# A change to a kernel

A Trainium2 kernel in raw Bass. Each change is traced through the code before it is run; then its result is given, and at the end why.

## The inputs

From the reference program:

~~~python
D_MODEL = 1024
BATCH = 1
SEQ = 128
DEPTH = 2
DEC_BATCH = 1
DEC_SEQ = 512
PAST_LEN = 128
GRID_W = 64
Q_BLOCK = 128
EPS = 1e-6
ROPE_THETA = 10000.0
N_MLA = (DEPTH + 1) // 2
N_GQA = DEPTH // 2
MLA_HEADS = 16
MLA_NOPE = 64
MLA_ROPE = 32
MLA_V = 64
Q_LORA = 384
KV_LORA = 256
KV_DIM = KV_LORA + MLA_ROPE
MLA_SCALE = 1.0 / math.sqrt(MLA_NOPE + MLA_ROPE)
GQA_HEADS = 16
GQA_KV_HEADS = 4
GQA_GROUP = GQA_HEADS // GQA_KV_HEADS
GQA_HEAD_DIM = 64
GQA_SCALE = 1.0 / math.sqrt(GQA_HEAD_DIM)
N_GROUPS = 4
EXPERTS_PER_GROUP = 4
N_EXPERTS = N_GROUPS * EXPERTS_PER_GROUP
TOP_K = 2
EXPERT_FF = 256
kernel_name = "hybrid_mla_gqa_hmoe_diffusion_step"
_drawn_inputs = setup_inputs
def setup_inputs(seed: int = 0) -> dict:
    key = jax.random.key(seed)
    ks = iter(jax.random.split(key, 40))
    f32 = jnp.float32
    D = D_MODEL
    def nrm(shape, scale):
        return scale * jax.random.normal(next(ks), shape, f32)
    def gain(shape):
        return 1.0 + 0.05 * jax.random.normal(next(ks), shape, f32)
    return {
        "x_prompt": nrm((BATCH, SEQ, D), 1.0),
        "x_sample": nrm((DEC_BATCH, DEC_SEQ, D), 1.0),
        "cache_mla": nrm((DEC_BATCH, N_MLA, PAST_LEN, KV_DIM), 1.0),
        "cache_gqa": nrm((DEC_BATCH, N_GQA, PAST_LEN, 2, GQA_KV_HEADS, GQA_HEAD_DIM), 1.0),
        "c": nrm((DEC_BATCH, D), 1.0),
        "c_ctx": nrm((D,), 1.0),
        "ada_w": nrm((DEPTH, D, 6 * D), 0.5 * D ** -0.5),
        "ada_b": nrm((DEPTH, 6 * D), 0.01),
        "norm_mix": gain((DEPTH, D)),
        "norm_ffn": gain((DEPTH, D)),
        "mla_w_dq": nrm((N_MLA, D, Q_LORA), D ** -0.5),
        "mla_q_norm": gain((N_MLA, Q_LORA)),
        "mla_w_uq": nrm((N_MLA, Q_LORA, MLA_HEADS * (MLA_NOPE + MLA_ROPE)), Q_LORA ** -0.5),
        "mla_w_dkv": nrm((N_MLA, D, KV_DIM), D ** -0.5),
        "mla_kv_norm": gain((N_MLA, KV_LORA)),
        "mla_w_uk": nrm((N_MLA, KV_LORA, MLA_HEADS, MLA_NOPE), KV_LORA ** -0.5),
        "mla_w_uv": nrm((N_MLA, KV_LORA, MLA_HEADS, MLA_V), KV_LORA ** -0.5),
        "mla_w_o": nrm((N_MLA, MLA_HEADS * MLA_V, D), (MLA_HEADS * MLA_V) ** -0.5),
        "gqa_w_qkv": nrm((N_GQA, D, (GQA_HEADS + 2 * GQA_KV_HEADS) * GQA_HEAD_DIM), D ** -0.5),
        "gqa_q_norm": gain((N_GQA, GQA_HEAD_DIM)),
        "gqa_k_norm": gain((N_GQA, GQA_HEAD_DIM)),
        "gqa_w_o": nrm((N_GQA, GQA_HEADS * GQA_HEAD_DIM, D), (GQA_HEADS * GQA_HEAD_DIM) ** -0.5),
        "moe_w_group": nrm((DEPTH, D, N_GROUPS), D ** -0.5),
        "moe_b_group": nrm((DEPTH, N_GROUPS), 0.01),
        "moe_w_expert": nrm((DEPTH, D, N_EXPERTS), D ** -0.5),
        "moe_b_expert": nrm((DEPTH, N_EXPERTS), 0.01),
        "moe_w_gate": nrm((DEPTH, N_EXPERTS, D, EXPERT_FF), D ** -0.5),
        "moe_w_up": nrm((DEPTH, N_EXPERTS, D, EXPERT_FF), D ** -0.5),
        "moe_w_down": nrm((DEPTH, N_EXPERTS, EXPERT_FF, D), EXPERT_FF ** -0.5),
        "final_norm": gain((D,)),
    }
def setup_inputs(seed=0):
    import zlib
    import numpy as np
    out = dict(_drawn_inputs(seed))
    spreads = {}
    factors = {'cache_mla': 4.451,
     'cache_gqa': 5.08,
     'ada_b': 3.662,
     'mla_q_norm': 8.0,
     'gqa_q_norm': 8.0,
     'moe_b_group': 5.744,
     'moe_b_expert': 8.0}
    for name, (base, spread) in spreads.items():
        noise = np.random.default_rng([zlib.crc32(name.encode()), seed]).standard_normal(out[name].shape)
        drawn = base * np.exp(spread * noise) if base else spread * noise
        out[name] = __import__('jax').numpy.asarray(drawn.astype(out[name].dtype))
    for name, factor in factors.items():
        out[name] = (out[name] * factor).astype(out[name].dtype)
    return out
~~~

## The kernel

This version passes the check below. Parts that the changes do not touch are left out, as marked.

~~~python
from contextlib import ExitStack
import numpy as np
import concourse.bass as bass
from concourse import mybir
F32 = mybir.dt.float32
I32 = mybir.dt.int32
ALU = mybir.AluOpType
ACT = mybir.ActivationFunctionType
AX = mybir.AxisListType
ds = bass.ds
P = 128
D = 1024
KD = D // P
NTILE = 5
LAT = NTILE - 1
NKEYT = 6
KEYS = NKEYT * P
LKEYS = 5 * P
EPS = 1e-6
HEADS = 16
PAIR = HEADS // 2
NOPE, ROPE, VD = 64, 32, 64
QD = NOPE + ROPE
QL, KVL = 384, 256
KV = KVL + ROPE
KVH, HD = 4, 64
NG, EPG = 4, 4
NE = NG * EPG
# ... lines 29 to 33 left out
OVER = SLOT_TILES - NE
# ... lines 35 to 38 left out
BANK = 512
# ... lines 40 to 58 left out
ADA_SLOT = (0, 1, 2, 3, 5, 6, 4, 0, 1, 2, 3, 4, 0, 1, 2, 0, 1)
PART_ROWS = ((0, 2 * KD), (2 * KD, 6 * KD))
KCH, QCH = KEYS // 2, TOK // 2
MAKES = ("k", "k", "q", "q", "q", "q")
# ... lines 63 to 68 stand in the diff
ROUNDS = (SLOT_TILES - RING_N - 1) // RING_N
LOOPED = RING_N * ROUNDS
MASKED = -3.0e38
C_ID, C_PS, C_ONE = 0, P, P + 4
C_TRI, C_CM = C_ONE + P, C_ONE + 2 * P
C_SM = C_CM + LAT * ROPE
C_CG = C_SM + LAT * ROPE
C_SG = C_CG + LAT * HD
C_CQ = C_SG + LAT * HD
C_R4 = C_CQ + TOK
C_TI = C_R4 + NG
# ... lines 80 to 87 left out
C_END = C_IO + P
MODC = 4 * KD
STATS = {"mix0": (0, 0), "ffn0": (1, 5), "mix1": (2, 10), "ffn1": (3, 13), "end": (4, 18)}
VB_COND, VB_QN, VB_BIAS, VB_GAIN, VB_END = 0, 16, 19, 35, 43
def bmid(ap, n):
    return ap.unsqueeze(1).broadcast_to([ap.shape[0], n, ap.shape[1]])
def blast(ap, n):
    return ap.unsqueeze(2).broadcast_to([ap.shape[0], ap.shape[1], n])
def split(ap, a):
    return ap.rearrange("p (a b) -> p a b", a=a)
# ... lines 98 to 111 left out
def program(nc, ctx, A, O):
    def sb(name, cols, dt=F32):
        return ctx.enter_context(nc.sbuf_tensor(name, [P, cols], dt))
# ... lines 115 to 117 left out
    def S(name, layer=None):
        key = name if layer is None else f"{name}_{layer}"
        if key not in sems:
            sems[key] = ctx.enter_context(nc.semaphore(key))
        return sems[key]
    const = sb("const", C_END)
    X = sb("X", NTILE * D)
# ... lines 125 to 129 left out
    qkn_row = sb("qkn_row", 2 * HD)
    rbias, rw = sb("rbias", 2 * NR), sb("rw", KD * RWC)
    ssq_half = sb("ssq_half", 1)
    ssq, rstd, st = sb("ssq", NTILE), sb("rstd", NTILE), sb("st", 2 * NTILE)
    hst, hsum, hinv = sb("hst", HEADS), sb("hsum", HEADS), sb("hinv", HEADS)
    pst = sb("pst", 3 * (HEADS + KVH))
# ... lines 136 to 138 left out
    ps = ctx.enter_context(nc.psum_tensor("ps", [P, 8 * BANK], F32))
# ... lines 140 to 142 left out
    ident, ones, tri = const[:, C_ID:C_ID + P], const[:, C_ONE:C_ONE + P], const[:, C_TRI:C_TRI + P]
    def bank(b, n=BANK, at=0):
        return ps[:, b * BANK + at:b * BANK + at + n]
    def ring(at, n):
        return arena[:, at:at + n]
    def ar(at, n):
        return arena[:, RING + at:RING + at + n]
    def xt(t):
        return X[:, t * D:(t + 1) * D]
    w_wo0, w_wo1, w_uq = ring(0, SLOT), ring(SLOT, SLOT), ring(SLOT, 6144)
    ada_slot = (ring(10240, KD * AW), ring(13312, KD * AW), ring(0, KD * AW), ring(3072, KD * AW), ring(6144, KD * AW),
                ar(6144, KD * AW), ar(9728, KD * P))
    gate_a = ar(17664, 2 * D)
    y_rows = ring(0, NTILE * D)
    w_dq, w_dkv, w_uk, w_uv = ar(0, KD * QL), ar(3072, KD * KV), ar(15232, 2 * D), ar(19008, 2 * D)
    m_key, m_ql, m_rope, kvn_row = ar(17280, NKEYT * KV), ar(25216, 2 * QL), ar(25984, 2 * ROPE), ar(9216, KVL)
    x_junk, m_junk = ar(10752, D), ar(5376, QL + KVL)
# ... lines 160 to 166 stand in the diff
    PT = ar(18560, 4 * LKEYS)
    W_PT = ((ar(18944, NB * QW), ar(18944 + NB * QW, NB * QW)), (ring(12288, NB * QW), ring(12288 + NB * QW, NB * QW)))
    W_PP = ring(12288 + 2 * NB * QW, 2 * P)
    oT = (ar(21120, PAIR * TOK), ar(21504, PAIR * TOK))
    mod_raw = (ar(26624, AW), ar(26624 + AW, AW))
    modg, zeros = ar(27392, ADA_G * P), ar(25216, D)
    vecb = modg[:, 0:P]
    e_h, e_hT, e_junk, e_r, e_row = ar(0, NTILE * D), ar(6144, 2 * D), ar(8192, D), ar(9216, 1024), ar(11776, 4 * D)
    e_LT, e_first = ar(10816, P), ar(10944, TOK)
    gate_m, norm_row = ar(11776, 2 * D), ar(13824, D)
    e_sil, e_hid, e_hidT = (ar(6144 + k * RING_N * FF, RING_N * FF) for k in range(3))
    e_xs, e_xsT, e_y = (ar(15872 + k * RING_N * D, RING_N * D) for k in range(3))
    gu_slot = (ring(2 * SLOT, SLOT), ring(3 * SLOT, SLOT), ring(0, SLOT))
    dn_slot = (ring(SLOT, HALF_SLOT), ring(SLOT + HALF_SLOT, HALF_SLOT), ar(25088, HALF_SLOT))
    e_g = [ar(2 * D * b, 2 * D) for b in range(4)]
    w_pair = e_r[:, R_W:R_W + 2 * NTILE]
    def step(s):
        m, r = divmod(s, PER_PAIR)
        it, odd = divmod(r, 2)
        return m, it, 2 * m + odd, P if it == 0 else LKEYS
# ... lines 187 to 190 left out
    def pt_out(l, s):
        m, it, h, keys = step(s)
# ... lines 193 to 196 left out
        half, at = divmod(it - 1, 2)
# ... lines 198 to 203 left out
        at = (s % 2) * 2 * BANK
# ... lines 205 to 208 left out
        half = LKEYS // 2
# ... lines 210 to 216 left out
    def oT_block(l, m, it, n=1):
        at = m * TOK + it * P
# ... lines 219 to 275 left out
    def _(sp):
# ... lines 277 to 364 left out
        load(S("uq_landed"), w_uq, A["mla_w_uq"], HEADS * P)
        sp.wait_ge(S("ada_made"), ADA_0 - 2)
        load(S("wo_landed", 0), w_wo0, A["mla_w_o"][0], BANK, 0)
# ... lines 368 to 370 left out
        load(S("wo_landed", 0), w_wo1, A["mla_w_o"][0], BANK, BANK)
        sp.wait_ge(S("ada_made"), ADA_ALL)
        R = experts(0)
        for b in range(3):
# ... lines 375 to 378 left out
            load(landed(name), slot_of(name), A["gqa_w_qkv"][0], BANK, b * BANK)
        for s in range(RING_N):
            free("dn", s, R)
        sp.wait_ge(S("projected"), NTILE + NTILE)
        load(S("wo_landed", 1), w_wo0, A["gqa_w_o"][0], BANK, 0)
        load(S("wo_landed", 1), w_wo1, A["gqa_w_o"][0], BANK, BANK)
        experts(1)
        for t in range(NTILE):
            sp.wait_ge(S("y_ready"), t + 1)
            dst = O[0][0] if t == 0 else O[1][0, (t - 1) * P:t * P, :]
            sp.dma_start(dst, y_rows[:, t * D:(t + 1) * D]).then_inc(S("results_stored"), 16)
# ... lines 390 to 395 stand in the diff
            pool.dma_start(dst, src).then_inc(S("late_inputs"), 16)
        pool.wait_ge(S("turned_out", 0), NKEYT)
        pool.memset(zeros, 0.0).then_inc(S("zero_made"), 1)
        pool.wait_ge(S("zero_made"), 1)
        for a in range(0, ROWS, KD * P):
            b = min(a + KD * P, ROWS)
            n = (b - a) // P
            pool.dma_start(slots[a:b, :].rearrange("(p r) n -> p r n", r=n), bmid(zeros, n)).then_inc(S("table_zeroed"), 16)
        pool.wait_ge(S("table_zeroed"), 16 * ZEROINGS)
        for l in range(2):
# ... lines 406 to 413 left out
            for t in range(NTILE):
                if t >= 4:
                    pool.wait_ge(S("combined", l), t - 3)
                for c in range(2):
                    pool.indirect_dma_start(
# ... lines 419 to 424 stand in the diff
            act.dma_start(dst, src).then_inc(S("first_inputs"), 16)
        act.dma_start(xt(0), A["x_prompt"][0]).then_inc(S("x_landed0"), 16)
        for dst, src in inputs:
# ... lines 428 to 430 left out
        def square(t, junk):
            act.activation(junk, xt(t), ACT.Square, accum_out=ssq[:, t:t + 1]).then_inc(S("squared"), 1)
            act.drain()
        def root(name, a, b, batch=0):
            n = STATS[name][1] + batch + 1
            act.wait_ge(S("mean"), n)
            act.activation(st[:, NTILE + a:NTILE + b], st[:, a:b], ACT.Sqrt).then_inc(S("root"), 1)
        def mod_out(j):
# ... lines 439 to 445 left out
            act.activation(raw, ada_bank(j), ACT.Copy).then_inc(S("ada_out"), 1)
# ... lines 447 to 471 left out
        def scale(l, t):
# ... lines 473 to 476 left out
            act.activation(a, a, ACT.Copy, scale=w_pair[:, t:t + 1]).then_inc(S("scaled"), 1)
        def heads(l, hook):
            g = l * STEPS
            for s in range(STEPS + 2):
                if s >= 2:
# ... lines 482 to 484 left out
                    m, it = step(j)[0:2]
                    if l == 0 and j >= 4:
                        act.wait_ge(S("pv_done"), (j - 4) // 2 + 1)
                    if l and m:
                        act.wait_ge(S("pv_done"), wide_done(m - 1, HALF[(it - 1) // 2] if it else CTX))
                    turned = ps[:, 4 * BANK:4 * BANK + keys]
                    act.activation(pt_out(l, j), split(turned, NB) if l and it else turned, ACT.Copy).then_inc(S("pt_ready"), 1)
                if s < STEPS:
                    keys = step(s)[3]
                    act.wait_ge(S("max_ready"), g + s + 1)
                    b = s % HEADS
                    act.activation(split(pbuf(l, s, keys), 2 if keys > P else 1), scores(s, keys), ACT.Exp, bias=hst[:, b:b + 1],
                                   accum_out=hsum[:, b:b + 1]).then_inc(S("exp_ready"), 1)
                    hook(l, *divmod(s, PER_PAIR))
        def key_out(m, c):
            act.wait_ge(S("made"), len(MAKES) * m + c + 1)
# ... lines 501 to 506 stand in the diff
                if r == at:
                    mod_out(j)
            if (m, r) == (0, 3):
# ... lines 510 to 523 left out
        def experts(l):
            def hT_out(t):
# ... lines 526 to 528 left out
                if t == LAT:
                    act.wait_ge(S("half_turned"), l + 1)
                    act.activation(hT[:, 0:BANK], bank(0), ACT.Copy).then_inc(S("half_hT"), 1)
                    act.wait_ge(S("h_turned"), NTILE * l + t + 1)
                    act.activation(hT[:, BANK:D], bank(1), ACT.Copy).then_inc(S("hT_out"), 1)
                else:
                    act.wait_ge(S("h_turned"), NTILE * l + t + 1)
                    act.activation(hT, ps[:, 0:D], ACT.Copy).then_inc(S("hT_out"), 1)
            def parts_out(t):
                act.wait_ge(S("logits_part"), NTILE * l + t + 1)
                act.activation(e_LT, bank(2, P), ACT.Copy).then_inc(S("parts_out"), 1)
# ... lines 540 to 544 left out
            for t in range(NTILE + 2):
# ... lines 546 to 552 left out
                if t == LAT:
# ... lines 554 to 556 left out
                    act.activation(e_junk[:, BANK:D], xt(LAT)[:, BANK:D], ACT.Square, accum_out=ssq[:, LAT:NTILE]).then_inc(S("squared"), 1)
                    act.drain()
# ... lines 559 to 561 left out
            act.activation(r_ex, r_sh, ACT.Exp).then_inc(S("r_exp"), 1)
# ... lines 563 to 565 left out
            if l == 0:
                act.dma_start(g_V[:, 0:NK], A["cache_gqa"][0, 0, :, 1].rearrange("t h d -> t (h d)")).then_inc(S("cache_landed"), 16)
# ... lines 568 to 571 left out
            def y_out(t, u, r, last=False):
# ... lines 573 to 575 left out
                act.activation(y, ps[:, 6 * BANK:8 * BANK], ACT.Copy).then_inc(S("y_out", l), 1)
# ... lines 577 to 581 left out
            act.activation(e_xsT[:, BANK:D], bank(5), ACT.Copy).then_inc(S("first_half"), 1)
            act.wait_ge(S("rows_scattered"), 32 * NTILE * l + 16 * 2 * NTILE)
            act.drain().then_inc(S("y_out", l), 1)
            for b in range(RING_N):
                act.drain().then_inc(S(f"y_stored{b}", l), 16)
# ... lines 587 to 606 left out
        def turned_m(t):
            j = t if t > 0 else 5 if t == 0 else 0
            act.wait_ge(S("turned", 0), t + 2)
            if t >= 0:
                for m in range(3):
                    act.activation(m_qlT[:, m * TOK + t * P:m * TOK + (t + 1) * P], bank(4, P, m * P), ACT.Identity,
                                   scale=colb[:, VB_QN + m:VB_QN + m + 1])
# ... lines 614 to 618 left out
        for t in range(NTILE):
            if t + 2 < NTILE:
                x_stats(t + 2)
            act.wait_ge(S("projected"), t + 1)
            act.activation(m_junk[:, 0:QL], bank(2, QL), ACT.Square, accum_out=pst[:, 0:1])
            act.activation(m_junk[:, QL:QL + KVL], bank(3, KVL), ACT.Square, accum_out=pst[:, 1:2]).then_inc(S("proj_squared", 0), 1)
            act.wait_ge(S("proj_mean", 0), t + 1)
            act.activation(pst[:, 4:6], pst[:, 2:4], ACT.Sqrt).then_inc(S("proj_root", 0), 1)
            if t == 0:
                act.wait_ge(S("proj_out", 0), 1)
# ... lines 629 to 635 left out
        def values_out(j):
            act.wait_ge(S("v_made"), j + 1)
            act.activation(m_V[:, j * D:(j + 1) * D], ps[:, 0:2 * BANK], ACT.Copy).then_inc(S("v_even"), 1)
# ... lines 639 to 647 left out
        scale(0, 0)
        scale(0, 1)
        square_g(0)
        root("mix1", 0, 1)
        scale(0, 2)
        square_g(1)
        root("mix1", 1, 2, 1)
        scale(0, 3)
        square_g(2)
        scale(0, 4)
        square_g(3)
        square_g(4)
        root("mix1", 2, NTILE, 2)
# ... lines 661 to 667 stand in the diff
                        act.activation(q_of, split(ps[odd * HD:(odd + 1) * HD, 5 * BANK:7 * BANK], 8), ACT.Copy, scale=SCALE[1])
            for half, at, n, start in g_keys_of(j):
# ... lines 670 to 685 stand in the diff
                act.wait_ge(S("proj_out", 1), 1)
                act.dma_start(O[3][0, 0, :, 1].rearrange("t h d -> t (h d)"), g_V[:, 5 * NK:6 * NK]).then_inc(S("state_stored", 1), 16)
            else:
# ... lines 689 to 695 stand in the diff
        act.dma_start(norm_row, A["final_norm"].unsqueeze(0).broadcast_to([P, D])).then_inc(S("final_landed"), 16)
        scale(1, 0)
        scale(1, 1)
        for t in range(NTILE):
            act.wait_ge(S("combined", 1), t + 1)
            square(t, e_junk)
            if t + 2 < NTILE:
                scale(1, t + 2)
            root("end", t, t + 1, t)
    @block.vector
    def _(dve):
        def settle():
            dve.drain()
        nc.vector.memset(ps[:, 5 * BANK:8 * BANK], 0.0).then_inc(S("parts_cleared"), 1)
        dve.wait_ge(S("cols_turned"), 1)
        nc.vector.tensor_copy(colb[:], bank(4, VB_END)).then_inc(S("cols_ready"), 1)
        def modulation(l, part):
# ... lines 713 to 718 left out
            nc.vector.tensor_reduce(m, modg[0:rows].rearrange("p (g n) -> p n g", g=ADA_G), AX.X, ALU.add)
            settle()
            nc.vector.tensor_tensor(m, m, mod_vec[0:rows, 0:P], ALU.add)
            settle()
            nc.vector.scalar_tensor_tensor(m, m, mod_vec[0:rows, 2 * P:2 * P + 1], mod_vec[0:rows, P:2 * P],
                                           ALU.add, ALU.mult).then_inc(S("mod_ready"), 1)
# ... lines 725 to 736 left out
        def row_stats(name, a, b, batch=0):
            phase, first = STATS[name]
            dve.wait_ge(S("squared"), NTILE * phase + b)
            nc.vector.tensor_scalar(st[:, a:b], ssq[:, a:b], 1.0 / D, EPS, ALU.mult, ALU.add).then_inc(S("mean"), 1)
# ... lines 741 to 747 left out
        def mod_cols(l, t):
            v = 0 if t == 0 else 1
            dve.wait_ge(S("n_turned"), NTILE * l + t + 1)
            if t >= 2:
                dve.wait_ge(S("projected"), NTILE * l + t - 1)
# ... lines 753 to 757 left out
        def rope(out0, out1, cs, sn):
            nc.vector.tensor_tensor(out0, cs[..., 0], sn[..., 1], ALU.subtract)
            return nc.vector.tensor_tensor(out1, sn[..., 0], cs[..., 1], ALU.add)
        def residual(l, it):
            dve.wait_ge(S("mixed"), NTILE * l + it + 1)
# ... lines 763 to 767 left out
            nc.vector.tensor_tensor(xt(it), xt(it), mix, ALU.add).then_inc(S("mix_out"), 1)
# ... lines 769 to 771 left out
        def latent_out(m):
            dve.wait_ge(S("pv_done"), m * NTILE + NTILE)
            nc.vector.tensor_copy(oT_block(0, m, 1, LAT), bank(6)).then_inc(S("oT_latent"), 1)
# ... lines 775 to 805 left out
        def query_out(m, i):
# ... lines 807 to 809 left out
            nc.vector.tensor_tensor(m_qT[:, at:at + QCH], bank(7, QCH), const[:, C_CQ + c * QCH:C_CQ + (c + 1) * QCH], ALU.mult)\
                .then_inc(S("made_out"), 1)
        def hook(l, m, r):
            if l == 0 and m + 1 < PAIR and r in MAKE_AT:
                i = MAKE_AT.index(r)
# ... lines 815 to 824 left out
            if l and m:
                if r == CTX_OUT - PER_PAIR:
                    prompt_out(l, m - 1)
# ... lines 828 to 833 stand in the diff
            if t == 0:
                dve.wait_ge(S("inputs"), 16 * len(inputs))
            if t == 1:
                dve.wait_ge(S("late_inputs"), 16 * len(late_inputs))
            dve.wait_ge(S("proj_squared", 0), t + 1)
            nc.vector.tensor_scalar(pst[:, 2:3], pst[:, 0:1], 1.0 / QL, EPS, ALU.mult, ALU.add)
            nc.vector.tensor_scalar(pst[:, 3:4], pst[:, 1:2], 1.0 / KVL, EPS, ALU.mult, ALU.add).then_inc(S("proj_mean", 0), 1)
            dve.wait_ge(S("proj_root", 0), t + 1)
            nc.vector.reciprocal(pst[:, 6:8], pst[:, 4:6])
            settle()
            if t >= 2:
                dve.wait_ge(S("turned", 0), t)
            j = t if t > 0 else 5
            key = m_key[:, j * KV:(j + 1) * KV]
            nc.vector.tensor_scalar(m_ql[:, (t % 2) * QL:(t % 2 + 1) * QL], bank(2, QL), pst[:, 6:7], None, ALU.mult)
            nc.vector.scalar_tensor_tensor(key[:, 0:KVL], bank(3, KVL), pst[:, 7:8], kvn_row, ALU.mult, ALU.mult)
            pe_ = bank(3, ROPE, KVL)
            if t == 0:
                nc.vector.tensor_copy(key[:, KVL:KV], pe_).then_inc(S("proj_out", 0), 1)
            else:
                cs, sn = m_rope[:, 0:ROPE], m_rope[:, ROPE:2 * ROPE]
                at = (t - 1) * ROPE
                nc.vector.tensor_tensor(cs, pe_, const[:, C_CM + at:C_CM + at + ROPE], ALU.mult)
                nc.vector.tensor_tensor(sn, pe_, const[:, C_SM + at:C_SM + at + ROPE], ALU.mult)
                settle()
# ... lines 859 to 892 stand in the diff
                    if l == 0:
                        row_stats("mix0", t + 2, t + 3, t + 2)
                    norm(l, t + 2)
# ... lines 896 to 905 left out
        def values_out(j):
            dve.wait_ge(S("v_made"), j + 1)
            nc.vector.tensor_copy(m_V[:, j * D:(j + 1) * D], ps[:, 2 * BANK:4 * BANK]).then_inc(S("v_odd"), 1)
# ... lines 909 to 938 left out
        def pick(l, t):
            lg, o, m = rt(T_LG, NR), rt(T_O, NR), rt(T_M, G5)
            dve.wait_ge(S("logits"), NTILE * l + t + 1)
            op(nc.vector.tensor_tensor(lg, bank(2, NR, P), rbias[:, l * NR:(l + 1) * NR], ALU.add)).then_inc(S("logits_in"), 1)
# ... lines 943 to 949 left out
            op(nc.vector.tensor_tensor(M, m12[:, 0:NE], m12[:, NE:], ALU.add)).then_inc(S("picked"), 1)
# ... lines 951 to 968 left out
        def choose_first(t):
            oh, rows = e_first[:, t * P:(t + 1) * P], const[:, C_IO:C_IO + P]
            op(nc.vector.tensor_scalar(oh, rows, rt(R_PL + 2 * t, 1), None, ALU.is_equal))
            op(nc.vector.scalar_tensor_tensor(oh, rows, rt(R_PL + 2 * t + 1, 1), oh, ALU.is_equal, ALU.add)).then_inc(S("first_chosen"), 1)
        def routing(l):
# ... lines 974 to 978 left out
            over, nt, cs, c2 = new(LAT * NE), new(NE), new(NE), new(NE)
# ... lines 980 to 991 left out
            index = const[:, C_TI:C_TI + OVER]
# ... lines 993 to 1019 left out
        def experts(l):
# ... lines 1021 to 1024 left out
            for t in range(LAT):
# ... lines 1026 to 1036 left out
                nc.vector.scalar_tensor_tensor(h, h, rstd[:, t:t + 1], e_row[:, (2 * v + 1) * D:(2 * v + 2) * D],
                                               ALU.mult, ALU.add).then_inc(S("h_ready"), 1)
            pick(l, LAT - 2)
            x, h, b = xt(LAT), e_h[:, LAT * D:NTILE * D], mix_bank(LAT)
            for half in range(2):
# ... lines 1042 to 1045 left out
                nc.vector.tensor_tensor(x[:, c], x[:, c], bank(b + half), ALU.add).then_inc(S("mix_out" if half else "half_out"), 1)
# ... lines 1047 to 1054 left out
            for half in range(2):
                c = slice(half * BANK, (half + 1) * BANK)
                nc.vector.scalar_tensor_tensor(h[:, c], h[:, c], rstd[:, LAT:NTILE], e_row[:, 3 * D:4 * D][:, c],
                                               ALU.mult, ALU.add).then_inc(S("h_ready") if half else S("half_h"), 1)
# ... lines 1059 to 1080 left out
            nc.vector.tensor_copy(e_xsT[:, 0:BANK], bank(4)).then_inc(S("xsT_ready", l), 1)
# ... lines 1082 to 1098 left out
        def combine(l, t):
# ... lines 1100 to 1104 left out
            nc.vector.scalar_tensor_tensor(a, b, w_pair[:, NTILE + t:NTILE + t + 1], a, ALU.mult, ALU.add)
            settle()
            nc.vector.tensor_tensor(a, a, gate_m[:, v * D:(v + 1) * D], ALU.mult)
            settle()
            nc.vector.tensor_tensor(xt(t), xt(t), a, ALU.add).then_inc(S("combined", l), 1)
        def final(t):
            row_stats("end", t, t + 1, t)
# ... lines 1112 to 1117 stand in the diff
        mod_cols(1, 0)
        combine(0, 1)
        row_stats("mix1", 1, 2, 1)
# ... lines 1121 to 1135 left out
    def _(pe):
        mm = nc.tensor.matmul
        def turn(out, in_, rows=P):
            return nc.tensor.transpose(out, in_, ident[0:rows, 0:rows])
        pe.wait_ge(S("first_inputs"), 16 * len(first_inputs))
        turn(bank(4, VB_END), vecb[0:VB_END], VB_END).then_inc(S("cols_turned"), 1)
# ... lines 1142 to 1152 left out
        def turn_mods(l):
            pe.wait_ge(S("mod_ready"), 2 * l)
            turn(bank(4 - l, MODC), modt[0:MODC, :], MODC).then_inc(S("mod_turned"), 1)
        def turn_tile(l, t):
# ... lines 1157 to 1159 left out
            for k in range(KD):
                last = turn(ps[:, k * P:(k + 1) * P], xn[l](t)[:, k * P:(k + 1) * P])
            last.then_inc(S("n_turned"), 1)
        def project(l, t, parts, out_sem):
            pe.wait_ge(S("hT_ready"), NTILE * l + t + 1)
# ... lines 1165 to 1170 stand in the diff
                for k in range(KD):
                    last = mm(bank(2 + b, cols), hT[l](t)[:, k * P:(k + 1) * P], w[:, k], start=k == 0, stop=k == KD - 1)
            last.then_inc(S("projected"), 1)
        def mix(l, it, part):
            if it == 0 and part == 0:
# ... lines 1176 to 1179 left out
            if it >= 2 and part == 0:
                pe.wait_ge(S("mix_out"), l * NTILE + it - 1)
            half, ks = part // 2, range(KD // 2 * (part % 2), KD // 2 * (part % 2 + 1))
            w = split((w_wo0, w_wo1)[half], KD)
            for k in ks:
                last = mm(bank(mix_bank(it) + half), oT_block(l, k, it), w[:, k], start=k == 0, stop=k == KD - 1)
            if part == 1 and it == LAT:
# ... lines 1187 to 1196 left out
        def heads(l, score, v_of, hook):
            g = l * STEPS
            def pair(p, half):
                m, it = divmod(p, NTILE)
# ... lines 1201 to 1266 left out
        def sum_parts(j):
            pe.wait_ge(S("ada_out"), j + 1)
            l, at, w = ADA_ITEMS[j]
            for a in range(0, w, P):
                k = (at + a) // P
                last = mm(bank(4, MODC)[:, k::2 * KD], mod_raw[j % 2][:, a:a + P], const[:, C_PS:C_PS + 2], start=True, stop=True)
# ... lines 1273 to 1280 left out
        def turn_keys_m(t):
            j = t if t > 0 else 5 if t == 0 else 0
            if t >= 0:
                pe.wait_ge(S("proj_out", 0), t + 1)
                pe.wait_ge(S("turned_out", 0), t + 1)
                for m in range(3):
                    turn(bank(4, P, m * P), m_ql[:, (t % 2) * QL + m * P:(t % 2) * QL + (m + 1) * P])
            key = m_key[:, j * KV:(j + 1) * KV]
# ... lines 1289 to 1302 stand in the diff
            for h in range(KVH):
                last = turn(ps[0:HD, 7 * BANK + h * P:7 * BANK + (h + 1) * P], k[:, h * HD:(h + 1) * HD])
            last.then_inc(S("turned", 1), 1)
        def projection(l, parts, turn_keys, out_sem):
# ... lines 1307 to 1309 left out
                pe.wait_ge(S("inputs"), 16 * len(inputs))
            turn_keys(-1)
            for t in range(NTILE):
# ... lines 1313 to 1319 stand in the diff
                        ada(j)
            turn_keys(NTILE - 1)
        projection(0, ((w_dq, QL, (S("dq_landed"), 32)), (w_dkv, KV, (S("dkv_landed"), 32))), turn_keys_m, S("proj_out", 0))
# ... lines 1323 to 1339 left out
        def values(j):
# ... lines 1341 to 1343 left out
            for n in range(2):
                for k in range(2):
                    last = mm(bank(2 * (j % 2) + n), m_ckvT[:, k * KEYS + j * P:k * KEYS + (j + 1) * P],
                              w[:, k, n * BANK:(n + 1) * BANK], start=k == 0, stop=k == 1)
            last.then_inc(S("v_made"), 1)
        for i in range(len(MAKES)):
            if i == 1:
                pe.wait_ge(S("turned_out", 0), NKEYT)
            if i == MAKES.index("q"):
# ... lines 1353 to 1358 left out
        def score_m(s):
            m, it, h, keys = step(s)
            if s == 0:
                pe.wait_ge(S("v_even"), NKEYT // 2)
                pe.wait_ge(S("v_odd"), NKEYT // 2)
# ... lines 1364 to 1367 left out
            at = (h % 4) * TOK + it * P
            for c in range(keys // w):
                k = (h % 4) * KEYS + first + c * w
# ... lines 1371 to 1376 stand in the diff
            for j, at in zip(ada_in(l, m), ADA_AT):
                if r == at:
                    spare_free(l, m, r)
                    ada(j)
        heads(0, score_m, lambda h, j: m_V[:, j * D + h * VD:j * D + (h + 1) * VD], hook)
        def experts(l):
            def turn_h(t):
                pe.wait_ge(*(S("half_h"), l + 1) if t == LAT else (S("h_ready"), NTILE * l + t + 1))
                if t:
                    pe.wait_ge(S("hT_out"), NTILE * l + t)
                for k in range(KD):
                    if t == LAT and k == KD // 2:
                        last.then_inc(S("half_turned"), 1)
                        pe.wait_ge(S("h_ready"), NTILE * l + NTILE)
                    last = turn(ps[:, k * P:(k + 1) * P], e_h[:, t * D + k * P:t * D + (k + 1) * P])
                last.then_inc(S("h_turned"), 1)
            def logits_part(t):
                pe.wait_ge(*(S("half_hT"), l + 1) if t == LAT else (S("hT_out"), NTILE * l + t + 1))
                if t:
                    pe.wait_ge(S("logits_in"), NTILE * l + t)
                for r in range(KD // ADA_G):
                    if t == LAT and r:
# ... lines 1399 to 1404 left out
            def logits(t):
                pe.wait_ge(S("parts_out"), NTILE * l + t + 1)
                mm(bank(2, NR, P), e_LT, const[:, C_SEL:C_SEL + NR], start=True, stop=True).then_inc(S("logits"), 1)
# ... lines 1408 to 1417 left out
            def feed_first(t, half):
                if t == 0 and half == 0:
                    pe.wait_ge(S("mix_out"), NTILE * l + LAT)
# ... lines 1421 to 1473 left out
            def down(t, u, more=0, less=0):
# ... lines 1475 to 1478 left out
                for n in range(2):
                    for k in range(2):
                        last = mm(bank(6 + n), e_hidT[:, nth(u, FF)][:, k * P:(k + 1) * P],
                                  w[:, k, n * BANK:(n + 1) * BANK], start=k == 0, stop=k == 1)
# ... lines 1483 to 1498 left out
        def of_slot(name):
            return slot_of((name, 1, 0)), BANK, (landed((name, 1, 0)), place[(name, 1, 0)][2])
        projection(1, (of_slot("qkv0"), of_slot("qkv1"), of_slot("qkv2")), turn_keys_g, S("proj_out", 1))
# ... lines 1502 to 1507 stand in the diff
                half = slice(HD * c, HD * (c + 1))
                last = mm(scores(s, keys)[:, c], g_qT[half, q:q + P], g_kT[half, at:at + w], start=True, stop=True)
            return last
        heads(1, score_g, lambda h, j: g_V[:, j * NK + (h // 4) * HD:j * NK + (h // 4 + 1) * HD], hook)
        experts(1)
def constants():
# ... lines 1514 to 1519 left out
    t = np.arange(LAT * P)
    row, col = (t // GRID_W).astype(np.float32), (t % GRID_W).astype(np.float32)
    for dim, at_c, at_s in ((ROPE, C_CM, C_SM), (HD, C_CG, C_SG)):
# ... lines 1523 to 1525 left out
        for f, at in ((np.cos, at_c), (np.sin, at_s)):
            v = np.repeat(f(ang).astype(np.float32), 2, axis=1).reshape(LAT, P, dim)
            c[:, at:at + LAT * dim] = v.transpose(1, 0, 2).reshape(P, LAT * dim)
    q = np.zeros((P, TOK), np.float32)
    q[0:QD] = SCALE[0]
    lanes = np.concatenate([c[:, at:at + LAT * ROPE].reshape(P, LAT, ROPE).transpose(2, 1, 0).reshape(ROPE, LAT * P)
                            for at in (C_CM, C_SM)])
    q[NOPE:QD, P:] = lanes[0:ROPE] * np.float32(SCALE[0])
    q[QD:P, P:] = lanes[ROPE:] * np.float32(SCALE[0]) * np.where(np.arange(ROPE) % 2, 1, -1).astype(np.float32)[:, None]
# ... lines 1535 to 1547 left out
def kernel(**inputs):
# ... lines 1549 to 1565 left out
    turned = uq[:, :, NOPE:].reshape(QL, HEADS, ROPE // 2, 2)[..., ::-1].reshape(QL, HEADS, ROPE)
# ... lines 1567 to 1578 left out
~~~

## The check

Each version is built for the chip and then run in the instruction-level simulator with its race detector on. The run must end, and the outputs must be finite and agree with the reference within bounds. A version can fail by a data race, a semaphore race, a deadlock, NaN or inf, wrong values, a read of memory that it has not written, or a refusal by the build. The simulator fills memory that was never written with NaN and refuses most reads of bytes that still belong to an earlier tile.

## Change 1, to the kernel above

~~~diff
--- before.py
+++ after.py
@@ -63,6 +63,7 @@
 MAKE_AT = (0, 1, 3, 6, 7, 8)
 ADA_AT = (2, 9)
 PROMPT_AT = 4
+Q_TURN_AT, Q_OUT_AT = 5, ((5, 6), (6, 7))
 NQ, NK = HEADS * HD, KVH * HD
 SCALE = (QD ** -0.5, HD ** -0.5)
 RING_N = 3
@@ -160,7 +161,16 @@
     m_V, m_kT, m_qT = ar(0, NKEYT * D), ar(6144, 4 * KEYS), ar(9216, 4 * TOK)
     m_ckvT, m_qlT = ar(11776, 2 * KEYS), ar(13312, 3 * TOK)
     g_qT, g_V, g_kT = ar(0, HEADS * TOK), ar(10240, NKEYT * NK), ar(15872, KVH * G_KEYS)
+    g_turn = ar(13824, 4 * LAT * HD)
     g_qk, g_a, g_b, g_cache = ar(17664, 2 * (NQ + NK)), ar(20224, NQ + NK), ar(21504, NQ + NK), ar(14848, NK)
+    g_last, g_last_a, g_last_b = (ar(22784 + k * (NQ + NK), NQ + NK) for k in range(3))
+    def qk_cols(t, a, b):
+        return g_last[:, a * HD:b * HD] if t == LAT else g_qk[:, (t % 2) * (NQ + NK) + a * HD:(t % 2) * (NQ + NK) + b * HD]
+    def last_query(half, odd):
+        return (split(g_qT[half * HD:(half + 1) * HD], HEADS)[:, odd::2, LAT * P:NTILE * P],
+                split(ps[odd * HD:(odd + 1) * HD, 6 * BANK:8 * BANK], 8))
+    def qk_work(t, i, a, b):
+        return ((g_a, g_b), (g_last_a, g_last_b))[t == LAT][i][:, a * HD:b * HD]
     xn = [lambda t, o=o: ar(o + (t % 2) * D, D) for o in (21120, 23040)]
     hT = [lambda t, o=o: ar(o + (2 + t % 2) * D, D) for o in (21120, 23040)]
     Pb = (ar(17280, 2 * LKEYS), ar(17664, 2 * LKEYS))
@@ -390,6 +400,18 @@
         sp.wait_ge(S("results_stored"), 16 * NTILE)
     @block.gpsimd
     def _(pool):
+        def turn_last_queries():
+            pool.wait_ge(S("last_scaled"), 1)
+            q = qk_cols(LAT, 0, HEADS)
+            work = [qk_work(LAT, i, 0, HEADS) for i in range(2)]
+            for i in range(2):
+                at = 2 * i * LAT * HD + (LAT - 1) * HD
+                nc.gpsimd.tensor_tensor(split(work[i], HEADS), split(q, HEADS), bmid(g_turn[:, at:at + HD], HEADS), ALU.mult)
+            pool.drain()
+            n = NQ // 2
+            out, cs, sn = split(q, n), split(work[0], n), split(work[1], n)
+            nc.gpsimd.tensor_tensor(out[..., 0], cs[..., 0], sn[..., 1], ALU.subtract)
+            nc.gpsimd.tensor_tensor(out[..., 1], sn[..., 0], cs[..., 1], ALU.add).then_inc(S("qk_ready"), 1)
         pool.memset(rw[:], 0.0).then_inc(S("router_cleared"), 1)
         pool.wait_ge(S("projected"), 1)
         for dst, src in late_inputs:
@@ -419,6 +441,8 @@
                         e_g[t % 4][:, c * D:(c + 1) * D], None, slots,
                         bass.IndirectOffsetOnAxis(ap=slot_i[:, 2 * t + c:2 * t + c + 1], axis=0))\
                         .then_inc(S(f"gathered{t % 4}"), 16)
+            if l == 0:
+                turn_last_queries()
     @block.scalar
     def _(act):
         for dst, src in first_inputs:
@@ -501,6 +525,11 @@
             at = (2 * m % 4) * KEYS + c * KCH
             act.activation(m_kT[0:NOPE, at:at + KCH], bank(7, KCH)[0:NOPE], ACT.Copy).then_inc(S("made_even"), 1)
         def hook(l, m, r):
+            if l and m == 0 and r in Q_OUT_AT[0]:
+                i = Q_OUT_AT[0].index(r)
+                act.wait_ge(S("turned", 1), NKEYT + 1)
+                out, in_ = last_query(i, 0)
+                act.activation(out, in_, ACT.Copy, scale=SCALE[1]).then_inc(S("last_queries"), 1)
             if l == 0 and m + 1 < PAIR and r < 2:
                 key_out(m + 1, r)
             for j, at in zip(ada_in(l, m), ADA_AT):
@@ -661,7 +690,7 @@
         def turned_g(t):
             j = t if t > 0 else 5 if t == 0 else 0
             act.wait_ge(S("turned", 1), t + 2)
-            if t >= 0:
+            if 0 <= t < LAT:
                 for half in range(2):
                     for odd in range(2):
                         q_of = split(g_qT[half * HD:(half + 1) * HD], HEADS)[:, odd::2, t * P:(t + 1) * P]
@@ -670,16 +699,26 @@
                 last = act.activation(split(g_kT[half * HD:(half + 1) * HD, :], KVH)[:, :, at:at + n],
                                       split(bank(7)[0:HD, :], KVH)[:, :, start:start + n], ACT.Copy)
             last.then_inc(S("turned_out", 1), 1)
+        def squares_g(t, a, b):
+            act.wait_ge(S("heads_out"), t + 1 + (t == LAT and a == 0))
+            act.activation(qk_work(t, 0, a, b), qk_cols(t, a, b), ACT.Square).then_inc(S("proj_squared", 1), 1)
+        def heads_out(t, a, b):
+            return act.activation(qk_cols(t, a, b), ps[:, 2 * BANK + a * HD:2 * BANK + b * HD], ACT.Copy)
+        def root_g(n, a, b):
+            act.wait_ge(S("proj_mean", 1), n)
+            act.activation(pst[:, 40 + a:40 + b], pst[:, 20 + a:20 + b], ACT.Sqrt).then_inc(S("proj_root", 1), 1)
         turned_g(-1)
-        for t in range(NTILE):
+        for t in range(LAT):
             act.wait_ge(S("projected"), NTILE + t + 1)
             if t >= 2:
                 act.wait_ge(S("turned", 1), t)
-            act.activation(g_qk[:, (t % 2) * (NQ + NK):(t % 2 + 1) * (NQ + NK)], ps[:, 2 * BANK:2 * BANK + NQ + NK], ACT.Copy)
+            heads_out(t, 0, HEADS + KVH).then_inc(S("heads_out"), 1)
             j = t if t > 0 else 5
             act.activation(g_V[:, j * NK:(j + 1) * NK], bank(4, NK, NK), ACT.Copy).then_inc(S("proj_out", 1), 1)
-            act.wait_ge(S("proj_mean", 1), t + 1)
-            act.activation(pst[:, 40:60], pst[:, 20:40], ACT.Sqrt).then_inc(S("proj_root", 1), 1)
+            if t:
+                act.wait_ge(S("qk_ready"), t)
+            squares_g(t, 0, HEADS + KVH)
+            root_g(t + 1, 0, HEADS + KVH)
             if t == 0:
                 act.wait_ge(S("qk_ready"), 1)
                 act.dma_start(O[3][0, 0, :, 0].rearrange("t h d -> t (h d)"), g_qk[:, NQ:NQ + NK]).then_inc(S("state_stored", 1), 16)
@@ -689,7 +728,17 @@
                 turned_g(t - 1)
                 if t == 1:
                     act.wait_ge(S("state_stored", 1), 32)
-        turned_g(NTILE - 1)
+        turned_g(LAT - 1)
+        act.wait_ge(S("projected"), 2 * NTILE)
+        heads_out(LAT, HEADS, HEADS + KVH).then_inc(S("heads_out"), 1)
+        squares_g(LAT, HEADS, HEADS + KVH)
+        heads_out(LAT, 0, HEADS).then_inc(S("heads_out"), 1)
+        act.activation(g_V[:, LAT * NK:(LAT + 1) * NK], bank(4, NK, NK), ACT.Copy).then_inc(S("proj_out", 1), 1)
+        root_g(NTILE, HEADS, HEADS + KVH)
+        squares_g(LAT, 0, HEADS)
+        turned_g(LAT)
+        root_g(NTILE + 1, 0, HEADS)
+        act.activation(ssq_half[:], tri[:, 0:1], ACT.Exp)
         act.wait_ge(S("turned_out", 1), NKEYT)
         heads(1, hook)
         experts(1)
@@ -828,6 +877,11 @@
                 for half in range(2):
                     if r == HALF_OUT[half] - PER_PAIR:
                         half_out(m - 1, half)
+            if l and m == 0 and r in Q_OUT_AT[1]:
+                i = Q_OUT_AT[1].index(r)
+                dve.wait_ge(S("turned", 1), NKEYT + 1)
+                out, in_ = last_query(i, 1)
+                nc.vector.tensor_scalar(out, in_, SCALE[1], None, ALU.mult).then_inc(S("last_queries"), 1)
             if (m, r) == (0, 7):
                 modulation(l, 1)
         def post_m(t):
@@ -859,34 +913,55 @@
                 out = split(key[:, KVL:KV], ROPE // 2)
                 rope(out[..., 0], out[..., 1], split(cs, ROPE // 2), split(sn, ROPE // 2)).then_inc(S("proj_out", 0), 1)
             settle()
+        W = NQ + NK
+        ALL_HEADS = HEADS + KVH
+        def turn_tables():
+            for i, at in enumerate((C_CG, C_SG)):
+                for k in range(2):
+                    nc.vector.tensor_tensor(split(g_turn[:, (2 * i + k) * LAT * HD:(2 * i + k + 1) * LAT * HD], LAT),
+                                            split(const[:, at:at + LAT * HD], LAT), bmid(qkn_row[:, k * HD:(k + 1) * HD], LAT), ALU.mult)
+        def scale_g(t, n, a, b):
+            qk = qk_cols(t, a, b)
+            dve.wait_ge(S("proj_squared", 1), n)
+            nc.vector.tensor_reduce(pst[:, a:b], split(qk_work(t, 0, a, b), b - a), AX.X, ALU.add)
+            settle()
+            nc.vector.tensor_scalar(pst[:, 20 + a:20 + b], pst[:, a:b], 1.0 / HD, EPS, ALU.mult, ALU.add).then_inc(S("proj_mean", 1), 1)
+            dve.wait_ge(S("proj_root", 1), n)
+            nc.vector.reciprocal(pst[:, a:b], pst[:, 40 + a:40 + b])
+            settle()
+            last = nc.vector.tensor_tensor(split(qk, b - a), split(qk, b - a), blast(pst[:, a:b], HD), ALU.mult)
+            settle()
+            return last
+        def times(t, i, a, b):
+            at = (2 * i + (a >= HEADS)) * LAT * HD + (t - 1) * HD
+            nc.vector.tensor_tensor(split(qk_work(t, i, a, b), b - a), split(qk_cols(t, a, b), b - a),
+                                    bmid(g_turn[:, at:at + HD], b - a), ALU.mult)
+        def rope_g(t, a, b):
+            n = (b - a) * HD // 2
+            out = split(qk_cols(t, a, b), n)
+            rope(out[..., 0], out[..., 1], split(qk_work(t, 0, a, b), n), split(qk_work(t, 1, a, b), n)).then_inc(S("qk_ready"), 1)
+            settle()
         def post_g(t):
-            W = NQ + NK
-            qk = g_qk[:, (t % 2) * W:(t % 2 + 1) * W]
-            heads_ = HEADS + KVH
-            dve.wait_ge(S("proj_out", 1), t + 1)
-            nc.vector.tensor_tensor(g_a, qk, qk, ALU.mult)
-            settle()
-            nc.vector.tensor_reduce(pst[:, 0:20], split(g_a, heads_), AX.X, ALU.add)
-            settle()
-            nc.vector.tensor_scalar(pst[:, 20:40], pst[:, 0:20], 1.0 / HD, EPS, ALU.mult, ALU.add).then_inc(S("proj_mean", 1), 1)
-            dve.wait_ge(S("proj_root", 1), t + 1)
-            nc.vector.reciprocal(pst[:, 0:20], pst[:, 40:60])
-            settle()
-            nc.vector.tensor_tensor(split(qk, heads_), split(qk, heads_), blast(pst[:, 0:20], HD), ALU.mult)
-            settle()
-            nc.vector.tensor_tensor(split(qk[:, 0:NQ], HEADS), split(qk[:, 0:NQ], HEADS), bmid(qkn_row[:, 0:HD], HEADS), ALU.mult)
-            last = nc.vector.tensor_tensor(split(qk[:, NQ:W], KVH), split(qk[:, NQ:W], KVH), bmid(qkn_row[:, HD:2 * HD], KVH),
-                                           ALU.mult)
-            if t > 0:
-                at = (t - 1) * HD
+            if t == LAT:
+                scale_g(t, NTILE, HEADS, ALL_HEADS)
+                times(t, 0, HEADS, ALL_HEADS)
+                times(t, 1, HEADS, ALL_HEADS)
                 settle()
-                nc.vector.tensor_tensor(split(g_a, heads_), split(qk, heads_), bmid(const[:, C_CG + at:C_CG + at + HD], heads_), ALU.mult)
-                nc.vector.tensor_tensor(split(g_b, heads_), split(qk, heads_), bmid(const[:, C_SG + at:C_SG + at + HD], heads_), ALU.mult)
+                rope_g(t, HEADS, ALL_HEADS)
+                scale_g(t, NTILE + 1, 0, HEADS).then_inc(S("last_scaled"), 1)
+                return
+            scale_g(t, t + 1, 0, ALL_HEADS)
+            if t == 0:
+                q, k = qk_cols(0, 0, HEADS), qk_cols(0, HEADS, ALL_HEADS)
+                nc.vector.tensor_tensor(split(q, HEADS), split(q, HEADS), bmid(qkn_row[:, 0:HD], HEADS), ALU.mult)
+                nc.vector.tensor_tensor(split(k, KVH), split(k, KVH), bmid(qkn_row[:, HD:2 * HD], KVH), ALU.mult).then_inc(S("qk_ready"), 1)
                 settle()
-                out = split(qk, W // 2)
-                last = rope(out[..., 0], out[..., 1], split(g_a, W // 2), split(g_b, W // 2))
-            last.then_inc(S("qk_ready"), 1)
-            settle()
+                return
+            for i in range(2):
+                times(t, i, 0, HEADS)
+                times(t, i, HEADS, ALL_HEADS)
+            settle()
+            rope_g(t, 0, ALL_HEADS)
         def projection(l, post):
             for t in range(NTILE):
                 if t + 2 < NTILE:
@@ -1112,6 +1187,7 @@
             nc.vector.scalar_tensor_tensor(y_rows[:, t * D:(t + 1) * D], xt(t), rstd[:, t:t + 1], norm_row, ALU.mult, ALU.mult)\
                 .then_inc(S("y_ready"), 1)
         experts(0)
+        turn_tables()
         combine(0, 0)
         row_stats("mix1", 0, 1)
         norm(1, 0)
@@ -1165,6 +1241,8 @@
             if t:
                 pe.wait_ge(out_sem, t)
             for b, (w, cols, landed) in enumerate(parts):
+                if l and t == LAT and b == 2:
+                    turn_keys_g(LAT - 1)
                 if t == 0:
                     pe.wait_ge(*landed)
                 w = split(w[:, 0:KD * cols], KD)
@@ -1289,14 +1367,17 @@
             for m in range(2):
                 turn(bank(5, P, m * P), key[:, m * P:(m + 1) * P])
             turn(ps[0:ROPE, 5 * BANK + 2 * P:5 * BANK + 3 * P], key[:, KVL:KV]).then_inc(S("turned", 0), 1)
+        def turn_queries_g(t, at):
+            for m in range(8):
+                last = turn(ps[:, at * BANK + m * P:at * BANK + (m + 1) * P], qk_cols(t, 2 * m, 2 * m + 2))
+            return last
         def turn_keys_g(t):
-            W = NQ + NK
             if t >= 0:
                 pe.wait_ge(S("qk_ready"), t + 1)
                 pe.wait_ge(S("turned_out", 1), t + 1)
-                for m in range(8):
-                    turn(ps[:, 5 * BANK + m * P:5 * BANK + (m + 1) * P], g_qk[:, (t % 2) * W + m * P:(t % 2) * W + (m + 1) * P])
-                k = g_qk[:, (t % 2) * W + NQ:(t % 2 + 1) * W]
+                if t < LAT:
+                    turn_queries_g(t, 5)
+                k = qk_cols(t, HEADS, HEADS + KVH)
             else:
                 pe.wait_ge(S("cache_landed"), 32)
                 k = g_cache
@@ -1313,7 +1394,7 @@
                 if t + 1 < NTILE:
                     turn_tile(l, t + 1)
                 project(l, t, parts, out_sem)
-                if t:
+                if 0 < t < LAT or l == 0 and t:
                     turn_keys(t - 1)
                 if l == 0:
                     for j in ada_between(t):
@@ -1371,6 +1452,9 @@
                 last = mm(scores(s, keys)[:, c], m_qT[:, at:at + P], m_kT[:, k:k + w], start=True, stop=True)
             return last
         def hook(l, m, r):
+            if l and m == 0 and r == Q_TURN_AT:
+                pe.wait_ge(S("qk_ready"), NTILE + 1)
+                turn_queries_g(LAT, 6).then_inc(S("turned", 1), 1)
             if l == 0 and m + 1 < PAIR and r in MAKE_AT:
                 spare_free(l, m, r)
                 make(m + 1, MAKE_AT.index(r))
@@ -1502,6 +1586,8 @@
         pe.wait_ge(S("turned_out", 1), NKEYT)
         def score_g(s):
             m, it, h, keys = step(s)
+            if m == 0 and it == LAT:
+                pe.wait_ge(S("last_queries"), 4)
             first, w = (LKEYS // 2, P) if keys == P else (0, keys // 2)
             at, q = (h // 4) * G_KEYS + first, h * TOK + it * P
             for c in range(keys // w):
~~~

### Trace

1. Hunks in order.
- Constants `Q_TURN_AT = 5`, `Q_OUT_AT = ((5, 6), (6, 7))`.
- Buffers `g_turn`, `g_last`, `g_last_a`, `g_last_b`, with helpers `qk_cols`, `last_query`, `qk_work`.
- Pool: `turn_last_queries` after the layer 0 gathers; waits `last_scaled`, increments `qk_ready`.
- Scalar: hook copies from banks 6 and 7, `last_queries`; `turned_g` skips queries of tile 4; squares move here (`heads_out`, `proj_squared`); tile 4 is unrolled; a dummy Exp goes into `ssq_half`.
- Vector: hook copies; `turn_tables`, `scale_g`, `times`, `rope_g`, `post_g`.
- PE: `turn_keys_g(3)` moves inside `project(1, 4)`; tile 4 queries are turned in the hook; `score_g` waits for `last_queries`.

2. Do the new buffers overlap live ones? `g_turn` is 13824..14848, ending where `g_cache` starts. `g_last` is 22784..24064, `g_last_a` ends at 25344, `g_last_b` at 26624, where `mod_raw` starts.
- `xn[1]` is 23040..25088 and `hT[1]` 25088..27136, so both overlap. The first write to `g_last` follows `act.wait_ge(S("projected"), 2 * NTILE)`. By then every layer 1 tile has been turned and projected. The vector engine reaches its writes through `proj_squared`, the pool through `last_scaled`, so both inherit that order.
- `oT[1]` is 21504..26624. Pairs 0 and 1 occupy 21504..22784, below `g_last`. Pair 2 is past the last query turn in pair 0.

3. `g_turn` lies in `e_row` (11776..15872) and equals `norm_row`. `turn_tables()` follows the vector engine's `experts(0)`, whose `h_ready` and `half_h` instructions are the printed readers of `e_row`. `gate_m` ends at 13824, so `combine(0, t)` is untouched. The `norm_row` load comes after scalar `experts(1)`. The scalar queue has then passed `turned` >= 7, which PE gives only after `qk_ready` >= 6, after the pool's table reads. The overlap is ordered.

4. Semaphore counts.
- `heads_out`: 1..4 for tiles 0..3, 5 for tile 4 keys, 6 for queries. `squares_g` waits `t + 1 + (t == LAT and a == 0)`: 1..4, 5, 6.
- `proj_squared`, `proj_mean` and `proj_root` each count 1..4, 5, 6, matching n = t+1, NTILE, NTILE+1.
- `qk_ready`: vector 1..5, pool 6. The pool waits `last_scaled`, attached to an instruction after the fifth increment, so the two engines' increments are ordered.
- `turned_1`: 1 for the cache, 2..6 for tiles 0..4, 7 for the queries. The hook waits NKEYT + 1 = 7.
- `last_queries`: scalar twice, vector twice. The sole threshold is 4, the full total, so no partial set meets it.

5. Does removing vector's wait on `proj_out` lose an order? `scale_g` now waits `proj_squared` t+1. That square waited for its own `heads_out`, so `g_qk` is complete. For g_a, the square at t = 1 waits `qk_ready` >= 1; at t = 3 it waits >= 3, after vector's last use of `g_a`. Overwriting `g_qk` at t = 2 still waits `turned` >= 2, tile 0's turn. Closed by those waits.

6. Does the projection deadlock at tile 4? PE starts `project(1, 4)` with `proj_out` >= 4, does parts 0 and 1, then `turn_keys_g(3)` needs `qk_ready` >= 4 and `turned_out` >= 4. Vector's `post_g(3)` needs only project 3 and scalar's t = 3 trip. Scalar's `turned_g(2)` in that trip needs `turned` >= 4, already given. Banks 5..7 receive the turn while part 2 goes to bank 4. Scalar then runs `turned_g(3)` on `turned` >= 5 and waits `projected` >= 10. There is no cycle.

7. Tail: scalar copies keys, squares them, copies queries and V, roots keys, squares queries, then waits in `turned_g(4)` for `turned` >= 6. PE needs `qk_ready` >= 5, which vector gives after `proj_root` 5, already issued. Vector next sends `proj_mean` 6 and waits `proj_root` 6, which scalar issues after `turned_g(4)`. It runs through.
`pst` columns 0:16 and 16:20 are disjoint for the two parts.

8. Same-engine hazards. `scale_g` settles after the reduce, the reciprocal and the multiply. `times` calls are settled before `rope_g`. Vector's key products go to columns 1024..1280 of `g_last_a`, while scalar squares queries into 0..1024. On the pool both products precede `pool.drain()`. The two output writes take disjoint lanes, each core staying on its own partitions. The Trainium skill's GPSIMD page warns of stale bytes where one core reads another core's partitions; no operand here does, and none is in PSUM.

9. Values. Table offset `(2 * i + k) * LAT * HD` matches `times` and the pool's `2 * i * LAT * HD + (LAT - 1) * HD`. Multiplying cos and sin by the gain at the same index gives x1·g1·sin in `sn[..., 1]`, the same rotation as before. Tile 0 keeps the plain gains. g_V index is 4 for tile 4.

10. Query turn. Eight transposes fill banks 6 and 7; even heads sit on partitions 0..63, odd on 64..127. `last_query(half, odd)` is [64, 8, 128] on both sides and equals the old mapping. Scalar and vector read the same two banks, but scalar reads quadrants 0 and 1, vector 2 and 3. The PSUM page states that different quadrants of a bank run clean. Their outputs are disjoint heads of `g_qT`.

11. Are banks 6 and 7 free at r = 5? `turned_g(3)` and `turned_g(4)` are covered by `turned_out` >= NKEYT before the heads. The layer 1 PV schedule is left out. Visible bounds: `CTX_OUT - PER_PAIR` and `HALF_OUT - PER_PAIR` evacuate pair 0 in pair 1, and half 0's last PT (j = 5) is copied at scalar step 7. A context PV before r = 5 cannot be excluded from the print. Later PV writes are guarded if issued after `score_g(8)`, which waits for all four copies.

12. Deadlock in the heads? `score_g(8)` needs scalar's hook 6 and vector's hook 7. Scalar's hook 6 follows PT out of j = 4 and exp 6; vector's hook 7 needs scores up to 7. Neither visibly needs score 8. PE's wait at hook 5 rests on the pool, which depends on scalar and vector work finished before their heads.

13. `Pb[1]` (17664..18944) and `W_PT[0]` from 18944 lie over `g_qk` and `g_a`; tile 4 queries live in `g_last` now, so exp at s = 0 does not clobber them. The dummy Exp writes `ssq_half`, one finite column; layer 0's use is long past, and `experts(1)` comes later.

14. No fault follows from the printed lines. The riskiest new access is the query turn into banks 6 and 7 during pair 0, closed on the later side by `pe.wait_ge(S("last_queries"), 4)` and open on the earlier side only through unseen PV lines. The shared two-engine `last_queries` count is a lesser risk. The forecast is a pass.

Verdict before the run: it passes the check (chance of passing: 77 in 100).

### Result

The version passed the check. It also gave the right result on a Trainium2 chip.

## Why change 1 passed

A near version failed with a data race:

~~~text
PsumBankConflict: PSUM bank conflict (core 0): DVE READ(ps) and the earlier Activation READ(ps) both use PSUM bank 6, partitions 0-31, and nothing orders them: the earlier instruction is Activation instruction #502 and engine DVE is only synchronized with Activation instructions through #501.
Prior Instruction I-2261 : ACT Activation wait:S[turned_1]>=7 out=[dt.float32@arena_set+16896:[[44288, 64], [1280, 8], [1, 128]]] in=[dt.float32@ps_set+3072:[[4096, 64], [1, 1024]], 0, 0.125, 0] func=ActivationFunctionType.Copy  update:S[last_queries]++1
[cut]
~~~

From that version to this one:

~~~diff
--- before.py
+++ after.py
@@ -529,5 +529,5 @@
                 i = Q_OUT_AT[0].index(r)
                 act.wait_ge(S("turned", 1), NKEYT + 1)
-                out, in_ = last_query(0, i)
+                out, in_ = last_query(i, 0)
                 act.activation(out, in_, ACT.Copy, scale=SCALE[1]).then_inc(S("last_queries"), 1)
             if l == 0 and m + 1 < PAIR and r < 2:
@@ -881,5 +881,5 @@
                 i = Q_OUT_AT[1].index(r)
                 dve.wait_ge(S("turned", 1), NKEYT + 1)
-                out, in_ = last_query(1, i)
+                out, in_ = last_query(i, 1)
                 nc.vector.tensor_scalar(out, in_, SCALE[1], None, ALU.mult).then_inc(S("last_queries"), 1)
             if (m, r) == (0, 7):
~~~

The riskiest place is the pair of copies that empty banks 6 and 7. In their hooks Scalar and Vector both wait only for `S("turned", 1)` at `NKEYT + 1`, which is 7, and nothing orders the first Vector copy against the first Scalar copy. Scalar runs at r = 5 and 6, Vector at r = 6 and 7.

What keeps them apart is the second argument of `last_query`, which picks the PSUM rows: `ps[odd * HD:(odd + 1) * HD, 6 * BANK:8 * BANK]`. Scalar calls `last_query(i, 0)` and always reads partitions 0 to 63. Vector calls `last_query(i, 1)` and always reads 64 to 127.

The near version called `last_query(0, i)` and `last_query(1, i)`. There `i` picked the rows, so both first copies read partitions 0 to 63 of both banks. The message names this overlap: a DVE READ and an Activation READ of `ps`, bank 6, partitions 0-31. Its Activation instruction carries `wait:S[turned_1]>=7`, spans 64 partitions, and updates `last_queries`. Neither copy waits for the other.

The deciding rule is on the PSUM skill page and in the message: two engines, reads included, must not use one bank and 32-partition quadrant unordered. The page measured such read pairs as collisions on trn2, and different quadrants of a bank as clean. The near version on a chip is not run.

The trace in hindsight. The forecast was right. Step 10 decided it: Scalar reads quadrants 0 and 1, Vector 2 and 3, and the two share banks 6 and 7. That is exactly what the near version broke.



Step 11 rested on the left-out layer 1 PV schedule and left open whether banks 6 and 7 are free before r = 5. The pass settles that for the simulator's race check, and the correct chip result shows no harm in that run. Step 12 also leaned on unprinted placement of the hooks and scores; both runs ended, so the doubted deadlock is absent.

To carry over. When two engines share the emptying of PSUM banks without a wait between them, work out the partitions each call reads, argument by argument, and check that they never share a bank and 32-partition quadrant, even when both only read.
